# A change to a kernel

A Trainium2 kernel in raw Bass. Each change is traced through the code before it is run; then its result is given, and at the end why.

## The inputs

From the reference program:

~~~python
D_MODEL = 1024
BATCH = 1
SEQ = 2048
DEPTH = 1
CHUNK = 64
HEAD_DIM = 64
EPS = 1e-6
A_HEADS = 8
A_KV_HEADS = 2
A_GROUP = A_HEADS // A_KV_HEADS
WINDOW = 128
WINDOW_CHUNKS = WINDOW // CHUNK
B_HEADS = 8
Q_RANK = 256
KV_RANK = 128
IDX_HEADS = 4
IDX_DIM = 64
TOPK_MAX = 256
B_QBLOCK = 128
D_MIX = A_HEADS * HEAD_DIM + B_HEADS * HEAD_DIM
D_FF = -(-8 * D_MODEL // (3 * 256)) * 256
IN_SIZES = (A_HEADS * HEAD_DIM,
            A_KV_HEADS * HEAD_DIM,
            A_KV_HEADS * HEAD_DIM,
            Q_RANK,
            KV_RANK,
            IDX_DIM,
            IDX_HEADS)
D_IN = sum(IN_SIZES)
kernel_name = "hymba_swa_sink_dsa_alibi_sandwich_adaln"
_drawn_inputs = setup_inputs
def setup_inputs(seed: int = 0) -> dict:
    key = jax.random.key(seed)
    ks = jax.random.split(key, 20)
    f32 = jnp.float32
    def nrm(k, shape, scale):
        return jax.random.normal(k, shape, f32) * scale
    def gain(k, n):
        return 1.0 + 0.05 * jax.random.normal(k, (DEPTH, n), f32)
    return {
        "x": jax.random.normal(ks[0], (BATCH, SEQ, D_MODEL), f32),
        "c": jax.random.normal(ks[1], (BATCH, D_MODEL), f32),
        "w_ada": nrm(ks[2], (DEPTH, D_MODEL, 6 * D_MODEL), 0.5 * D_MODEL ** -0.5),
        "b_ada": nrm(ks[3], (DEPTH, 6 * D_MODEL), 0.01),
        "g_pre_mix": gain(ks[4], D_MODEL),
        "g_post_mix": gain(ks[5], D_MODEL),
        "w_in": nrm(ks[6], (DEPTH, D_MODEL, D_IN), D_MODEL ** -0.5),
        "q_norm_g": gain(ks[7], Q_RANK),
        "kv_norm_g": gain(ks[8], KV_RANK),
        "w_uq": nrm(ks[9], (DEPTH, Q_RANK, B_HEADS * HEAD_DIM), Q_RANK ** -0.5),
        "w_qidx": nrm(ks[10], (DEPTH, Q_RANK, IDX_HEADS * IDX_DIM), Q_RANK ** -0.5),
        "w_ukv": nrm(ks[11], (DEPTH, KV_RANK, 2 * HEAD_DIM), KV_RANK ** -0.5),
        "a_sinks": nrm(ks[12], (DEPTH, A_HEADS), 0.5),
        "w_o": nrm(ks[13], (DEPTH, D_MIX, D_MODEL), D_MIX ** -0.5),
        "g_pre_ffn": gain(ks[14], D_MODEL),
        "g_post_ffn": gain(ks[15], D_MODEL),
        "w_gate_up": nrm(ks[16], (DEPTH, D_MODEL, 2 * D_FF), D_MODEL ** -0.5),
        "w_down": nrm(ks[17], (DEPTH, D_FF, D_MODEL), D_FF ** -0.5),
    }
def setup_inputs(seed=0):
    import zlib
    import numpy as np
    out = dict(_drawn_inputs(seed))
    spreads = {}
    factors = {'g_post_mix': 3.341,
     'kv_norm_g': 4.01,
     'a_sinks': 8.0,
     'g_pre_ffn': 3.076,
     'g_post_ffn': 3.94}
    for name, (base, spread) in spreads.items():
        noise = np.random.default_rng([zlib.crc32(name.encode()), seed]).standard_normal(out[name].shape)
        drawn = base * np.exp(spread * noise) if base else spread * noise
        out[name] = __import__('jax').numpy.asarray(drawn.astype(out[name].dtype))
    for name, factor in factors.items():
        out[name] = (out[name] * factor).astype(out[name].dtype)
    return out
~~~

## The kernel

This version passes the check below. Parts that the changes do not touch are left out, as marked.

~~~python
from contextlib import ExitStack
import concourse.bass as bass
from concourse import mybir
F32 = mybir.dt.float32
F32R = mybir.dt.float32r
BF16 = mybir.dt.bfloat16
F16 = mybir.dt.float16
I32 = mybir.dt.int32
ALU = mybir.AluOpType
ACT = mybir.ActivationFunctionType
AX = mybir.AxisListType
P = 128
D = 1024
T = 2048
# ... lines 15 to 17 left out
HEADS = 8
# ... lines 19 to 26 left out
NB = T // P
# ... lines 28 to 33 left out
BANK = 512
SLOPES = [2.0 ** (-8.0 * (h + 1) / HEADS) for h in range(HEADS)]
# ... lines 36 to 38 left out
class Resident:
    def __init__(self, ctx, nc):
# ... lines 41 to 45 left out
        self.w_uq = sb("w_uq", [P, Q_RANK // P, HEADS * HD])
# ... lines 47 to 51 left out
        self.sink = sb("sink", [P, HEADS])
# ... lines 53 to 56 left out
def modulation(nc, w, shared):
    with ExitStack() as ctx:
# ... lines 59 to 63 left out
        ccol = sb("ccol", [P, KD])
        cth = sb("cth", [P, KD])
        chalf = sb("chalf", [P, KD])
        ones = sb("ones_mod", [P, P])
        cwide = sb("cwide", [P, KD, P])
        wada = sb("wada", [P, NCH, KD, BANK])
        brow = sb("brow", [P, 2 * D])
        gain = sb("gain1", [P, D])
        scale = sb("scale1", [P, D])
        ps = ctx.enter_context(nc.psum_tensor("mod_ps", [P, NCH, BANK], F32))
        c_in = sem("c_in")
        small_in = sem("mod_small_in")
        wada_in = [sem("wada_in%d" % n) for n in range(NCH)]
        c_tanh = sem("c_tanh")
        c_steps = sem("c_steps")
        wide = sem("c_wide")
        prod = sem("mod_prod")
        summed = sem("mod_summed")
        block = ctx.enter_context(nc.Block())
        @block.sync
        def _(sp):
            with nc.allow_non_contiguous_dma(reason="c as one column per 128 channels: 4 KB"):
                sp.dma_start(ccol[:], w["c"].rearrange("a (k p) -> (a p) k", p=P)).then_inc(c_in, 16)
            wa = w["w_ada"].rearrange("(k p) n -> p k n", p=P)
            for n in range(NCH):
                sp.dma_start(wada[:, n], wa[:, :, n * BANK:(n + 1) * BANK]).then_inc(wada_in[n], 16)
                if n == 1:
                    sp.dma_start(brow[:], w["b_ada"][:, 0:2 * D].partition_broadcast(P)).then_inc(small_in, 16)
                    sp.dma_start(gain[:], w["g_pre_mix"].partition_broadcast(P)).then_inc(small_in, 16)
                    sp.dma_start(shared.x_in[:], w["x"][0:P, :]).then_inc(shared.x_loaded, 16)
            done = shared.weights_in
            sp.dma_start(shared.w_uq[:], w["w_uq"].rearrange("(k p) n -> p k n", p=P)).then_inc(done, 16)
            sp.dma_start(shared.w_qi[:], w["w_qidx"].rearrange("(k p) n -> p k n", p=P)).then_inc(done, 16)
            for i in range(2):
                sp.dma_start(shared.w_uk2[:, i * HD:(i + 1) * HD], w["w_ukv"][:, 0:HD]).then_inc(done, 16)
            sp.dma_start(shared.w_uv[:], w["w_ukv"][:, HD:]).then_inc(done, 16)
            sp.dma_start(shared.gq[:], w["q_norm_g"].partition_broadcast(P)).then_inc(done, 16)
            sp.dma_start(shared.gkv[:], w["kv_norm_g"].partition_broadcast(P)).then_inc(done, 16)
            sp.dma_start(shared.sink[:], w["a_sinks"].partition_broadcast(P)).then_inc(done, 16)
            sp.dma_start(shared.w_in[:], w["w_in"].rearrange("(k p) n -> p k n", p=P)
                         ).then_inc(shared.w_in_loaded, 16)
        @block.scalar
        def _(act):
            act.wait_ge(c_in, 16)
            nc.scalar.activation(cth[:], ccol[:], ACT.Tanh, scale=0.5).then_inc(c_tanh, 1)
        @block.vector
        def _(dve):
            nc.vector.memset(ones[:], 1.0).then_inc(c_steps, 1)
            dve.wait_ge(c_in, 16)
            nc.vector.tensor_scalar(chalf[:], ccol[:], 0.5, None, ALU.mult).then_inc(c_steps, 1)
            dve.wait_ge(c_steps, 2)
            dve.wait_ge(c_tanh, 1)
            nc.vector.scalar_tensor_tensor(shared.c_act[:], cth[:], 1.0, chalf[:], ALU.add, ALU.mult
                                           ).then_inc(c_steps, 1)
            dve.wait_ge(c_steps, 3)
            for k in range(KD):
                nc.vector.tensor_scalar(cwide[:, k, :], ones[:], shared.c_act[:, k:k + 1], None, ALU.mult
                                        ).then_inc(wide, 1)
            dve.wait_ge(small_in, 32)
            for n in range(NCH):
                dve.wait_ge(prod, n + 1)
                at = slice((n % 2) * BANK, (n % 2 + 1) * BANK)
                out = shared.pre[:, 1, at] if n < 2 else scale[:, at]
                nc.vector.tensor_tensor(out, ps[:, n, :], brow[:, n * BANK:(n + 1) * BANK], ALU.add
                                        ).then_inc(summed, 1)
            dve.wait_ge(summed, NCH)
            nc.vector.scalar_tensor_tensor(shared.pre[:, 0, :], scale[:], 1.0, gain[:], ALU.add, ALU.mult
                                           ).then_inc(c_steps, 1)
            dve.wait_ge(c_steps, 4)
        @block.tensor
        def _(pe):
            pe.wait_ge(wide, KD)
            for n in range(NCH):
                pe.wait_ge(wada_in[n], 16)
                for k in range(KD):
                    mm = nc.tensor.matmul(ps[:, n, :], cwide[:, k, :], wada[:, n, k, :],
                                          start=(k == 0), stop=(k == KD - 1))
                mm.then_inc(prod, 1)
SEARCH = [("bit", j) for j in range(32)] + [("ties", 0), ("ties", 1), ("bias", 0)]
ON_SCALAR = [("bit", j) for j in range(32)]
# ... lines 144 to 168 stand in the diff
        first = round(n * at / whole)
        at += wt
# ... lines 171 to 194 stand in the diff
GT1, SH2, SC2, GT2 = range(4)
def mixing_steps():
    steps = ([("norm", 0), ("transposes", 0)] + [("proj", 0, c) for c in range(5)]
             + [("queries", "A", 0), ("gains", 0), ("latent", 0), ("latent_up", 0), ("norm", 1)])
    beside = set()
    mods = 0
    vector, scalar = {}, {}
    for b in range(NB):
        if P * (b + 1) > TOPK:
            for all_of, mine in zip((vector, scalar), search_slots(b)):
                for slot, actions in mine.items():
                    all_of.setdefault(slot, []).extend(actions)
    def add(*side):
        steps.extend(side)
        beside.update(side)
    def front_a(b, h):
        add(*{0: [("transposes", b)], 3: [("proj", b, 0)], 4: [("proj", b, 1)], 5: [("proj", b, 2)],
              6: [("proj", b, 3)], 7: [("proj", b, 4)]}.get(h, []))
    def modulate():
        nonlocal mods
        if mods < MOD_STEPS:
            add(("mod", mods))
            mods += 1
    for b in range(2):
        for h in range(HEADS):
            steps.append(("head", "A", b, h, (), ()))
            front_a(b + 1, h)
            if h in (0, 1, 2, 4, 6, 7):
                modulate()
        steps += [("queries", "A", b + 1), ("gains", b + 1), ("latent", b + 1), ("latent_up", b + 1),
                  ("norm", b + 2)]
    for b in range(NB):
        nxt = b + 2 if b + 2 < NB else None
        if nxt:
# ... lines 229 to 252 stand in the diff
    return steps, beside
LAG = {"scalar": {"mod": 0, "mod_rows": 1, "transposes": 0, "proj": 0, "latent": 1, "latent_up": 1, "queries": 1},
       "vector": {"norm": 1, "latent": 2, "latent_up": 2, "queries": 2}}
WORK_USES = {"mod": lambda s: 1, "mod_rows": lambda s: 1, "transposes": lambda s: 2, "proj": lambda s: (s[2] + 1) % 2, "latent": lambda s: 2,
             "latent_up": lambda s: 1, "queries": lambda s: 1,
             "scores": lambda s: IDX_HEADS}
SPLITS = {"latent": 2, "latent_up": 3, "queries": 2}
def engine_order(engine):
    steps, beside = mixing_steps()
    out, late = [], []
    for s in steps:
        lag = LAG[engine].get(s[0], 0)
        if s in beside:
            if lag:
                late.append((lag, s))
            else:
                out.append(s)
            continue
        if s[0] != "head":
            out += [x for _, x in late]
            late = []
        out.append(s)
        late = [(n - 1, x) for n, x in late]
        out += [x for n, x in late if n == 0]
        late = [(n, x) for n, x in late if n > 0]
    return out + [x for _, x in late]
def key_tiles(kind, b):
    if kind == "B":
        return list(range(b + 1))
    return [b - 1, b] if b else [0]
def key_chunks(kind, b):
    cols = P * len(key_tiles(kind, b))
    return [(o, min(BANK, cols - o)) for o in range(0, cols, BANK)]
def key_slots(t):
    if t == 0 or t % 4:
        return t % 4, lambda ap: ap
    return slice(0, 5, 4), lambda ap: ap.unsqueeze(2).to_broadcast([HD, A_KV, 2, P])
class Plan:
    def __init__(self):
        self.steps = mixing_steps()[0]
        self.heads = [s[1:4] for s in self.steps if s[0] == "head"]
        self.head_no = {h: i for i, h in enumerate(self.heads)}
        self.chunk0, self.group0 = [], []
        m = t = 0
        for kind, b, h in self.heads:
            self.chunk0.append(m)
            self.group0.append(t)
            m += len(key_chunks(kind, b))
            t += -(-len(key_tiles(kind, b)) // 4)
        self.chunk0.append(m)
        self.group0.append(t)
        self.work0, self.score0, self.split0 = {}, {}, {}
        u = r = v = 0
        for s in self.steps:
            if s[0] in WORK_USES:
                self.work0[s] = u
                u += WORK_USES[s[0]](s)
            if s[0] == "scores":
                self.score0[s[1:]] = r
                r += IDX_HEADS
            if s[0] in SPLITS:
                self.split0[s] = v
                v += SPLITS[s[0]]
    def last_piece(self, kind, b):
        return self.chunk0[self.head_no[kind, b, HEADS - 1] + 1]
    def groups(self, i):
        tiles = key_tiles(*self.heads[i][0:2])
        return [tiles[j:j + 4] for j in range(0, len(tiles), 4)]
def mixing(nc, w, shared):
    plan = Plan()
    with ExitStack() as ctx:
        def sb(name, shape, dt=F32):
            return ctx.enter_context(nc.sbuf_tensor(name, shape, dt))
        def psum(name, shape):
            return ctx.enter_context(nc.psum_tensor(name, shape, F32))
        def sem(name):
            return ctx.enter_context(nc.semaphore(name))
        w_in, w_uq, w_qi, w_uk2, w_uv = shared.w_in, shared.w_uq, shared.w_qi, shared.w_uk2, shared.w_uv
        pre, gq, gkv, sink, x_in = shared.pre, shared.gq, shared.gkv, shared.sink, shared.x_in
        weights_in, x_loaded = shared.weights_in, shared.x_loaded
# ... lines 333 to 341 left out
        vb = sb("vb", [P, NB, HD])
        q_hi = {"A": sb("qa_hi", [P, HEADS, P], F32R), "B": sb("qb_hi", [P, HEADS, P], F32R)}
        q_lo = {"A": sb("qa_lo", [P, HEADS, P], F32R), "B": sb("qb_lo", [P, HEADS, P], F32R)}
# ... lines 345 to 376 left out
        neg_sink = sb("neg_sink", [P, HEADS])
        exp_sink = sb("exp_sink", [P, 2, HEADS])
        negmax = sb("negmax", [P, 4])
        total = sb("total", [P, 2, HEADS])
        rtotal = sb("rtotal", [P, HEADS])
        o_norm = sb("o_norm", [P, HEADS, HD])
# ... lines 383 to 407 left out
        work_free = sem("work_free")
# ... lines 409 to 415 left out
        piece_full = sem("piece_full")
# ... lines 417 to 422 left out
        bias_ready = sem("bias_ready")
# ... lines 424 to 436 left out
        def bias_of(kind, b, o, n):
            if kind == "A":
# ... lines 439 to 443 left out
        def _(sp):
# ... lines 445 to 449 left out
            for i, (kind, b) in enumerate(OUT_ORDER):
                if kind == "A" and 1 <= b and b + 2 < NB:
                    load_x(b + 2)
                sp.wait_ge(o_copied, i + 1)
                row0 = 0 if kind == "A" else HEADS * HD
                sp.dma_start(
                    w["mixT"][row0:row0 + HEADS * HD, b * P:(b + 1) * P].rearrange("(j p) t -> p j t", p=P),
# ... lines 457 to 460 left out
            sp.wait_ge(o_stored, 16 * 2 * NB)
        @block.gpsimd
        def _(pool):
# ... lines 464 to 478 left out
            def start_pick(b):
                if b > 3:
                    pool.wait_ge(bias_ready, b - 3)
                nc.gpsimd.memset(pick[:], 0).then_inc(pick_ready, 1)
            def move_pick(b, action):
                L = P * (b + 1)
                nth = b // 2 - 1
                if action[0] == "bit" and action[1] == 0:
                    pool.wait_ge(signs_summed, 32 * nth + 1)
                    link(nc.gpsimd.tensor_scalar(positive[:], less_more[:], float(L - 2 * TOPK), None, ALU.is_le))
                    link(nc.gpsimd.tensor_scalar(pick_back[:], positive[:], -1.0, None, ALU.add))
                    link(nc.gpsimd.tensor_scalar(positive[:], positive[:], 2.0, -1.0, ALU.mult, ALU.add))
                    link(nc.gpsimd.tensor_scalar(toward[:], power[:], positive[:], None, ALU.mult))
                    link(nc.gpsimd.tensor_scalar(toward_int[:], power[:], positive[:], None, ALU.mult))
                    nc.gpsimd.tensor_tensor(pick[:], pick_back[:], toward_int[:, 30:31], ALU.add
# ... lines 494 to 496 left out
                if action[0] == "bit":
                    j = action[1]
                    k = 31 - j
                    link(nc.gpsimd.tensor_tensor(pick_next[:], pick[:], toward_int[:, max(k - 1, 0):max(k - 1, 0) + 1],
                                                 ALU.add))
# ... lines 502 to 515 left out
            def modulate():
                pool.wait_ge(mod_copied, 1)
                pool.wait_ge(affine_in, 16 * AFFINE_LOADS)
                link(nc.gpsimd.tensor_tensor(mod_rows[:], mod_rows[:], mod_bias, ALU.add))
                link(nc.gpsimd.tensor_tensor(mod_rows[:], mod_rows[:], mod_gain, ALU.mult))
                nc.gpsimd.tensor_tensor(mod_rows[:], mod_rows[:], mod_add, ALU.add).then_inc(mod_made, 1)
            pool.wait_ge(weights_in, 16 * N_W)
            unshifted = []
            def shift():
                for b in unshifted:
                    pool.wait_ge(h_scaled, b + 1)
                    nc.gpsimd.tensor_tensor(x_in[:], x_in[:], pre[:, 1, :], ALU.add).then_inc(h_ready, 1)
                unshifted.clear()
            for s in plan.steps:
# ... lines 530 to 532 left out
                if s[0] == "scores" and s[2] == 0 and searched_by_scalar(s[1]):
                    start_pick(s[1])
                if s[0] == "head":
                    for b, action in s[5] + tuple(x for x in s[4] if x[1][0] == "above"):
                        move_pick(b, action)
                    shift()
                if s[0:4] == ("head", "B", NB - 1, 4):
                    modulate()
                if s[0] not in ("norm", "gains"):
# ... lines 542 to 548 left out
                for j, width in jobs:
                    link(nc.gpsimd.tensor_scalar(rstd[:, j:j + 1], ssq[:, j:j + 1], 1.0 / width, EPS,
                                                 ALU.mult, ALU.add))
# ... lines 552 to 557 left out
                if s[0] == "norm":
                    unshifted.append(b)
# ... lines 560 to 562 left out
        def _(pe):
# ... lines 564 to 578 left out
            def proj(s):
                _, b, part = s
                c = part // 2
                u = plan.work0["proj", b, 2 * c]
                if part == 0:
                    pe.wait_ge(work_free, plan.work0["transposes", b] + 2)
                    pe.wait_ge(scaled_in, 2 * HEADS)
# ... lines 586 to 592 left out
            def latent(s):
# ... lines 594 to 607 left out
            def latent_up(s):
                b = s[1]
                u = plan.work0[s]
                pe.wait_ge(work_free, plan.work0["latent", b] + 2)
# ... lines 612 to 619 left out
            def queries(s):
# ... lines 621 to 623 left out
                for n in range(4):
                    if kind == "A":
                        pe.wait_ge(work_free, plan.work0["proj", b, 0] + 1)
# ... lines 627 to 645 left out
            def scores(s):
                _, b, c = s
                u = plan.work0[s]
                pe.wait_ge(split_done, plan.split0["latent_up", b] + SPLITS["latent_up"])
                o, n = key_chunks("B", b)[c]
# ... lines 651 to 656 left out
            def piece(i, c):
                kind, b, h = plan.heads[i]
                g = h // (HEADS // A_KV)
                if c == 0 and h == 0:
                    last = ("latent_up", b) if kind == "A" else ("queries", "B", b)
                    pe.wait_ge(split_done, plan.split0[last] + SPLITS[last[0]])
                o, n = key_chunks(kind, b)[c]
# ... lines 664 to 667 left out
                if kind == "B":
# ... lines 669 to 672 left out
                for at, width, keys in spans:
                    out = ps[:, at:at + width]
# ... lines 675 to 688 left out
            def weighted_values(i, g):
# ... lines 690 to 694 left out
                o = OUT_ORDER.index((kind, b))
                if g == 0 and h == 0 and o >= 2:
                    pe.wait_ge(o_copied, o - 1)
                for j, kt in enumerate(tiles):
                    v = vb[:, kt, :] if kind == "B" else va[:, kt % 4, HD * (h // 4):HD * (h // 4 + 1)]
# ... lines 700 to 703 left out
            def turn_output(i):
                kind, b, h = plan.heads[i]
                if h < HEADS - 1:
                    return
                o = OUT_ORDER.index((kind, b))
# ... lines 709 to 713 left out
            def head(i):
                n = len(plan.heads)
                pieces = len(key_chunks(*plan.heads[i][0:2])) if i < n else 0
# ... lines 717 to 731 left out
            for s in plan.steps:
# ... lines 733 to 738 left out
                elif s[0] == "proj":
                    proj(s)
                elif s[0] == "latent":
                    latent(s)
                elif s[0] == "latent_up":
                    latent_up(s)
                elif s[0] == "queries":
                    queries(s)
                elif s[0] == "scores":
                    scores(s)
                elif s[0] == "head":
                    head(i)
                    i += 1
            for j in range(5):
                head(i + j)
        @block.scalar
        def _(act):
# ... lines 756 to 759 left out
            def norm(s):
                b = s[1]
                act.wait_ge(x_loaded, 16 * (b + 1))
                if b:
                    act.wait_ge(lat_rstd, b)
                    act.wait_ge(work_full, plan.work0["proj", b - 1, 4] + 1)
# ... lines 766 to 779 left out
            def turn_mod(s):
# ... lines 781 to 785 left out
                for i, name in enumerate(MOD_GAINS):
# ... lines 787 to 795 left out
            def transposes(s):
                u = plan.work0[s]
                if s[1] >= 5:
                    act.wait_ge(bias_ready, s[1] - 4)
# ... lines 800 to 802 left out
            def proj(s):
# ... lines 804 to 807 left out
                u = plan.work0["proj", b, 2 * c]
                if c == 0:
                    if b:
                        act.wait_ge(lat_ready, 2 * b)
                        act.wait_ge(work_full, plan.work0["queries", "A", b - 1] + 1)
# ... lines 813 to 828 left out
            def latent(s):
# ... lines 830 to 832 left out
                if b >= 4:
                    act.wait_ge(pv_done, plan.group0[plan.head_no["A", b - 3, HEADS - 1] + 1])
                nc.scalar.activation(va[:, b % 4, :], pj[:, C_VA:C_VA + P], ACT.Copy)
                if ("scores", b - 2, 0) in plan.work0:
                    act.wait_ge(relu_used, plan.score0[b - 2, len(key_chunks("B", b - 2)) - 1] + IDX_HEADS)
# ... lines 838 to 843 left out
                slots, twice = key_slots(b)
                nc.scalar.activation(ka[0:HD, :, slots, :], twice(pairs(keys[0:HD, 0:2 * P])), ACT.Copy)
# ... lines 846 to 851 left out
            def latent_up(s):
# ... lines 853 to 868 left out
            def queries(s):
# ... lines 870 to 881 left out
            def scores(s):
# ... lines 883 to 885 left out
                o, n = key_chunks("B", b)[c]
# ... lines 887 to 893 left out
            def exponent(i):
# ... lines 895 to 897 left out
                o = OUT_ORDER.index((kind, b))
                if h == 0 and o >= 2:
                    act.wait_ge(o_scaled, o - 1)
                if kind == "A":
# ... lines 902 to 912 left out
            def copy_output(i):
                kind, b, h = plan.heads[i]
                if h < HEADS - 1:
                    return
                o = OUT_ORDER.index((kind, b))
# ... lines 918 to 921 left out
            def sum_signs(b, action):
                L = P * (b + 1)
                j = action[1]
# ... lines 925 to 930 left out
            def head(i, actions=()):
                n = len(plan.heads)
                groups = len(plan.groups(i - 2)) if 2 <= i < n + 2 else 0
                waiting = list(actions)
# ... lines 935 to 943 left out
                for action in waiting:
                    sum_signs(*action)
# ... lines 946 to 948 left out
            for s in engine_order("scalar"):
# ... lines 950 to 957 left out
                elif s[0] == "proj":
                    proj(s)
                elif s[0] == "latent":
                    latent(s)
                elif s[0] == "latent_up":
                    latent_up(s)
                elif s[0] == "queries":
                    queries(s)
                elif s[0] == "scores":
                    scores(s)
                elif s[0] == "head":
                    head(i, s[5])
                    i += 1
            for j in range(6):
                head(i + j)
        @block.vector
        def _(dve):
# ... lines 975 to 987 left out
            def gains(s):
                b = s[1]
                dve.wait_ge(work_free, plan.work0["proj", b, 4] + 1)
# ... lines 991 to 995 left out
            def latent(s):
                b = s[1]
                dve.wait_ge(raw_ready, RAW_COUNT[s])
                slots, twice = key_slots(b)
                low(ka[HD:P, :, slots, :], twice(raw[HD:P, 0:2, :]), twice(k_hi[HD:P, 0:2, :]))
                low(ki[HD:P, b * P:(b + 1) * P], raw[HD:P, 2, :], k_hi[HD:P, 2, :])
            def latent_up(s):
# ... lines 1003 to 1009 left out
            def queries(s):
                kind = s[1]
                dve.wait_ge(raw_ready, RAW_COUNT[s])
                for r in range(2):
                    low(q_lo[kind][0:HD, r::2, :], raw[r * HD:(r + 1) * HD],
                        q_hi[kind][r * HD:(r + 1) * HD, r::2, :])
            def scores(s):
                _, b, c = s
                r = plan.score0[b, c]
                u = plan.work0[s]
                o, n = key_chunks("B", b)[c]
                for h in range(IDX_HEADS):
                    dve.wait_ge(work_free, u + 1)
                    wh = widx[:, b % 2, h:h + 1]
                    if h == 0:
                        ins = nc.vector.tensor_scalar(score[:, b % 2, o:o + n], relu[:, r % 2, 0:n], wh, None, ALU.mult)
                    else:
                        ins = nc.vector.scalar_tensor_tensor(score[:, b % 2, o:o + n], relu[:, r % 2, 0:n], wh,
                                                             score[:, b % 2, o:o + n], ALU.mult, ALU.add)
                    ins.then_inc(relu_used, 1)
                    r += 1
                    u += 1
                    dve.wait_ge(relu_used, r)
                if c < len(key_chunks("B", b)) - 1:
                    return
                L = P * (b + 1)
                nc.vector.memset(score[0:CHUNK, b % 2, L - CHUNK:L], LOWEST).then_inc(score_ready, 1)
                dve.wait_ge(score_ready, b - 1)
                if not searched_by_scalar(b):
                    link(nc.vector.memset(cand[:], 0))
            def search(b, action, between):
                if action[0] == "bit":
                    threshold_bit(b, action[1], between)
                elif action[0] == "above":
                    count_next(b, between)
                elif action[0] == "ties":
                    ties(b, action[1], between)
                else:
                    mask_bias(b)
            def count_next(b, between):
                L = P * (b + 1)
                nth = b // 2 - 1
                dve.wait_ge(pick_ready, 34 * nth + 33)
                nc.vector.tensor_scalar(above[:, 0:L], score[:, b % 2, 0:L], pick[:].bitcast(F32), None,
                                        ALU.is_ge, ALU.add, accum_out=less_more[:]).then_inc(pick_counted, 1)
                dve.wait_ge(pick_counted, nth + 1)
                between(3)
            def threshold_bit(b, j, between):
                L = P * (b + 1)
                link(nc.vector.tensor_scalar(above[:, 0:L], score[:, b % 2, 0:L], cand[:].bitcast(F32), None,
                                             ALU.is_ge, ALU.add, accum_out=count[:]), between, 1)
                bit = -1.0 if j == 0 else 2.0 ** (31 - j)
                following = 0 if j == 31 else 1 << (30 - j)
                link(nc.vector.tensor_scalar(reject[:], count[:], float(TOPK), bit, ALU.is_lt, ALU.mult),
                     between, 2)
                link(nc.vector.scalar_tensor_tensor(cand[:], cand[:], following, reject[:],
                                                    ALU.bitwise_xor, ALU.bitwise_xor), between)
            def ties(b, part, between):
                L = P * (b + 1)
                thr = (pick if searched_by_scalar(b) else cand)[:].bitcast(F32)
                if part == 0:
                    if searched_by_scalar(b):
                        dve.wait_ge(pick_ready, 34 * (b // 2))
                    if b + 3 < NB:
                        dve.wait_ge(x_ssq, b + 4)
                    else:
                        dve.wait_ge(lat_ssq, NB)
                    nc.vector.tensor_scalar(equal[:, 0:L], score[:, b % 2, 0:L], thr, None, ALU.is_equal)
                    between(1)
                    link(nc.vector.tensor_scalar(above[:, 0:L], score[:, b % 2, 0:L], thr, None,
                                                 ALU.is_lt, ALU.add, accum_out=count[:]), between, 2)
                    link(nc.vector.tensor_tensor_scan(rank[:, 0:L], equal[:, 0:L], equal[:, 0:L], 0.0,
                                                      ALU.add, ALU.max))
                    link(nc.vector.scalar_tensor_tensor(need[:], rank[:, L - 1:L], float(TOPK - L), count[:],
                                                        ALU.add, ALU.add), between)
                    return
                link(nc.vector.scalar_tensor_tensor(equal[:, 0:L], rank[:, 0:L], need[:], equal[:, 0:L],
                                                    ALU.is_gt, ALU.mult), between, 1)
                link(nc.vector.tensor_tensor(above[:, 0:L], above[:, 0:L], equal[:, 0:L], ALU.add), between)
            def mask_bias(b):
                L = P * (b + 1)
                dve.wait_ge(piece_read, plan.last_piece("B", b - 1))
                nc.vector.scalar_tensor_tensor(bias_b[:, 0:L], above[:, 0:L], -BIG, ndist[:, T - L:],
                                               ALU.mult, ALU.add).then_inc(bias_ready, 1)
            def logits(i, c):
                kind, b, h = plan.heads[i]
                pieces = len(key_chunks(kind, b))
                o, n = key_chunks(kind, b)[c]
                m = plan.chunk0[i] + c
                if c == 0 and i >= 4:
                    dve.wait_ge(pv_done, plan.group0[i - 3])
                if c == 0 and h == 0 and kind == "B" and b >= 2:
                    dve.wait_ge(bias_ready, b - 1)
                if c:
                    dve.wait_ge(piece_read, m)
                dve.wait_ge(piece_full, m + 1)
                least = mx[:, i % 2, c - 1:c] if c else neg_sink[:, h:h + 1] if kind == "A" else -LOWEST
                into = negmax[:, i % 4:i % 4 + 1] if c == pieces - 1 else mx[:, i % 2, c:c + 1]
                nc.vector.tensor_tensor_reduce(logit[:, i % 4, o:o + n], lbank[m % 2][:, 0:n], bias_of(kind, b, o, n),
                                               scale=-SLOPES[h], scalar=least, op0=ALU.add, op1=ALU.min,
                                               accum_out=into).then_inc(piece_read, 1)
            def scale_output(i):
                kind, b, h = plan.heads[i]
                if h < HEADS - 1:
                    return
                o = OUT_ORDER.index((kind, b))
                dve.wait_ge(pv_done, plan.group0[i + 1])
                sums = total[:, o % 2, :]
                if kind == "A":
                    link(nc.vector.tensor_tensor(sums, sums, exp_sink[:, o % 2, :], ALU.add))
                link(nc.vector.reciprocal(rtotal[:], sums))
                if o:
                    dve.wait_ge(o_turned, o)
                nc.vector.tensor_tensor(o_norm[:], obank[o % 2][:].rearrange("p (h d) -> p h d", d=HD),
                                        rtotal[:].unsqueeze(2).to_broadcast([P, HEADS, HD]),
                                        ALU.mult).then_inc(o_scaled, 1)
            def own_work(i, pieces, begin, end):
                for part in range(begin, end):
                    if part < pieces:
                        logits(i, part)
                    elif i >= 4:
                        scale_output(i - 4)
            def head(i, kind, b, h, actions):
                pieces = len(key_chunks(kind, b))
                last = [x for x in actions if x[1][0] == "bias"]
                actions = [x for x in actions if x[1][0] != "bias"]
                parts = pieces + 1
                done = 0
                def between(third):
                    nonlocal done
                    upto = parts * (3 * k + third) // (3 * len(actions))
                    own_work(i, pieces, done, upto)
                    done = upto
                for k, (n, action) in enumerate(actions):
                    search(n, action, between)
                own_work(i, pieces, done, parts)
                for n, action in last:
                    search(n, action, lambda third: None)
            dve.wait_ge(weights_in, 16 * N_W)
            for t in (*q_lo.values(), qi_lo):
                nc.vector.memset(t[HD:P, :, :].bitcast(F32), 0.0).then_inc(consts, 1)
            nc.vector.tensor_scalar(neg_sink[:], sink[:], -1.0, None, ALU.mult).then_inc(consts, 1)
            for h in range(HEADS):
                mine = w_uq[:, :, h * HD:(h + 1) * HD]
                nc.vector.tensor_scalar(mine, mine, 1.0 / SLOPES[h], None, ALU.mult).then_inc(scaled_in, 1)
            dve.wait_ge(dist_made, 2)
            dist = score[:, 0, :]
            link(nc.vector.tensor_scalar(logit[:, 0, 0:T], dist, -1.0, None, ALU.mult))
            link(nc.vector.tensor_tensor(dist, dist, logit[:, 0, 0:T], ALU.min))
            nc.vector.tensor_copy(ndist[:], dist).then_inc(consts, 1)
            link(nc.vector.tensor_copy(bias_a[:], dist[:, T - 2 * P:]))
            link(nc.vector.tensor_copy(bias_b[:, 0:2 * P], dist[:, T - 2 * P:]))
            nc.vector.memset(bias_a[CHUNK:P, 0:P], -BIG).then_inc(consts, 1)
            nc.vector.memset(bias_a[0:CHUNK, 0:CHUNK], -BIG).then_inc(consts, 1)
            nc.vector.memset(bias_a[0:CHUNK, 2 * P - CHUNK:], -BIG).then_inc(consts, 1)
            nc.vector.memset(bias_b[0:CHUNK, 2 * P - CHUNK:2 * P], -BIG).then_inc(consts, 1)
            dve.wait_ge(shared.w_in_loaded, 16)
            for h in range(HEADS):
                mine = w_in[:, :, h * HD:(h + 1) * HD]
                nc.vector.tensor_scalar(mine, mine, 1.0 / SLOPES[h], None, ALU.mult).then_inc(scaled_in, 1)
            dve.wait_ge(consts, N_CONST)
            i = 0
            for s in engine_order("vector"):
                if s[0] == "norm":
                    norm(s)
                elif s[0] == "gains":
                    gains(s)
                elif s[0] == "latent":
                    latent(s)
                elif s[0] == "latent_up":
                    latent_up(s)
                elif s[0] == "queries":
                    queries(s)
                elif s[0] == "scores":
                    scores(s)
                elif s[0] == "head":
                    head(i, *s[1:5])
# ... lines 1187 to 1196 left out
OUT_ORDER = [("A", 0), ("A", 1)] + [o for b in range(NB) for o in (("A", b + 2), ("B", b)) if o[1] < NB]
AFFINE_LOADS = 2 + sum(g is not None for g in MOD_GAINS)
N_CONST = 9
def project_output(nc, w):
    with ExitStack() as ctx:
# ... lines 1202 to 1248 left out
        def _(sp):
# ... lines 1250 to 1275 left out
            for i, r in enumerate((GT1, SC2, SH2)):
# ... lines 1277 to 1281 left out
            with sp.Fori(1, NB // 2 - 1) as j:
                for s in range(2):
                    tile(j, s, True)
            for s in range(2):
                tile(NB // 2 - 1, s, False)
            for s in range(2):
                store_h2T(NB - 2 + s, s)
            for s in range(2):
                sp.wait_ge(x1_stored[s], 16 * NB // 2)
                sp.wait_ge(h2T_stored[s], 16 + 16 * NB // 2)
        @block.gpsimd
        def _(pool):
            nc.gpsimd.memset(ident[:], 0.0).then_inc(pool_step, 1)
            for j, v in enumerate((-0.5, 1.0 / D, EPS)):
# ... lines 1296 to 1299 left out
            with pool.Fori(0, NB // 2) as j:
                for s in range(2):
                    for i in range(2):
# ... lines 1303 to 1308 left out
                        nc.gpsimd.tensor_tensor(root, root, cols[:, 2:3], ALU.add).then_inc(pool_step, 1)
# ... lines 1310 to 1312 left out
        def _(pe):
# ... lines 1314 to 1341 left out
            with pe.Fori(1, NB // 2) as j:
                for s in range(2):
                    tile(j, s)
            for s in range(2):
                turn(NB - 2 + s, s)
        @block.scalar
        def _(act):
# ... lines 1349 to 1381 left out
            with act.Fori(1, NB // 2 - 1) as j:
                for s in range(2):
                    tile(j, s, True)
            for s in range(2):
                tile(NB // 2 - 1, s, s == 0)
            for s in range(2):
                copy_turned(NB - 2 + s, NB // 2, s)
        @block.vector
        def _(dve):
# ... lines 1391 to 1394 left out
            def tile(j, s, more):
# ... lines 1396 to 1406 left out
                nc.vector.tensor_tensor(x1[:, s], x1[:, s], x[:, s], ALU.add).then_inc(x1_made, 1)
# ... lines 1408 to 1411 left out
                nc.vector.tensor_tensor(h2[:, s], h2[:, s], rows[:, 2, :], ALU.add).then_inc(h2_made, 1)
# ... lines 1413 to 1420 left out
            with dve.Fori(1, NB // 2 - 1) as j:
                for s in range(2):
                    tile(j, s, True)
            for s in range(2):
                tile(NB // 2 - 1, s, s == 0)
def ffn(nc, w):
    HALF = D // 2
# ... lines 1428 to 1430 left out
    with ExitStack() as ctx:
# ... lines 1432 to 1546 left out
        def _(pool):
            for j, v in enumerate((-0.5, 1.0 / D, EPS)):
                nc.gpsimd.memset(cols[:, j, :], v).then_inc(pool_step, 1)
            pool.wait_ge(pool_step, 3)
            def roots(c):
                pool.wait_ge(square_done, (c + 1) * 2 * TPC)
                nc.gpsimd.tensor_tensor(rstd[:], ssq[:, 0, :], ssq[:, 1, :], ALU.add).then_inc(pool_step, 1)
# ... lines 1554 to 1556 left out
                nc.gpsimd.tensor_tensor(rstd[:], rstd[:], cols[:, 2, :], ALU.add).then_inc(pool_step, 1)
# ... lines 1558 to 1562 left out
        def _(pe):
            def up_product(c, j, s, which):
                n = 2 * j + which
                bank = (gbank, ubank)[which][s]
                pe.wait_ge(panel_ready, c * PANELS + n + 1)
                pe.wait_ge((gated, act_made)[which], c * KF + j + 1)
                for k in range(KD):
                    wh, wl = p_hi[:, which, k * P:(k + 1) * P], p_lo[:, which, k * P:(k + 1) * P]
# ... lines 1571 to 1588 left out
            def chunk(c, first, last):
                with pe.Fori(0, KF // 2) as jj:
                    pe.wait_ge(x_split, 2 * (c + 1))
                    for s in range(2):
                        for which in range(2):
                            up_product(c, jj * 2 + s, s, which)
# ... lines 1595 to 1602 left out
        def _(act):
# ... lines 1604 to 1617 left out
            def up_step(c, j, s):
# ... lines 1619 to 1621 left out
                for which in range(2):
                    panel_high_part(c, j + 1, which)
# ... lines 1624 to 1666 left out
        def _(dve):
# ... lines 1668 to 1679 left out
            def up_step(c, j, s):
                dve.wait_ge(tanh_done, c * KF + j + 1)
                dve.wait_ge(act_ready, c * KF + j + 1)
                nc.vector.scalar_tensor_tensor(act32[:, s], th[:, s], 1.0, gbank[s][:], ALU.add, ALU.mult
# ... lines 1684 to 1694 left out
            def tail_tile(c, t):
# ... lines 1696 to 1700 left out
                for half, src in enumerate((first_half[:, t, :], dbank[t][:])):
                    at = slice(half * HALF, (half + 1) * HALF)
                    nc.vector.scalar_tensor_tensor(out[:, s, at], src, rstd[:, t:t + 1], row[:, at],
# ... lines 1704 to 1706 left out
                nc.vector.tensor_tensor(out[:, s], out[:, s], x1[:, s], ALU.add).then_inc(out_made, 1)
# ... lines 1708 to 1763 left out
~~~

## The check

Each version is built for the chip and then run in the instruction-level simulator with its race detector on. The run must end, and the outputs must be finite and agree with the reference within bounds. A version can fail by a data race, a semaphore race, a deadlock, NaN or inf, wrong values, a read of memory that it has not written, or a refusal by the build. The simulator fills memory that was never written with NaN and refuses most reads of bytes that still belong to an earlier tile.

## Change 1, to the kernel above

~~~diff
--- before.py
+++ after.py
@@ -144,25 +144,28 @@
 AFTER_SCALAR = [("above", 0), ("ties", 0), ("ties", 1), ("bias", 0)]
 def searched_by_scalar(b):
     return b % 2 == 1
-def vector_weight(b, slot):
-    it, kind, h = slot
-    scoring = it + 2 < NB and h <= 3
-    if kind == "A":
-        return (0.0 if it == b - 2 else 1.0 if h == 3 else 4.5) if scoring else 3.0
-    room = 0.5 + 0.41 * (it + 1)
-    if it + 3 < NB and h in (2, 4, 6):
-        room -= 1.0
-    if it == b - 2 and b > 2:
-        room -= {5: 2.0, 6: 100.0, 7: 100.0}.get(h, 0.0)
-    return max(room, 0.0)
-def scalar_weight(b, slot):
-    it, kind, h = slot
-    if kind == "A":
-        return 0.0 if it == b - 2 and h <= 3 else 1.8
-    room = 0.5 + 0.3 * (it + 1)
+BOTH_KINDS = [("A", 0), ("A", 1), ("A", 2), ("B", 0), ("A", 3), ("B", 1), ("A", 4), ("B", 2),
+              ("A", 5), ("B", 3), ("A", 6), ("B", 4), ("A", 7), ("B", 5), ("B", 6), ("B", 7)]
+def slots_of(it):
+    return BOTH_KINDS if it + 2 < NB else [("B", h) for h in range(HEADS)]
+SCORED = 3
+def vector_weight(b, it, at, kind):
+    both = it + 2 < NB
+    if both and at < SCORED:
+        if it == b - 2:
+            return 0.0
+        return 3.5 if at == 2 or b < 4 else 0.0
+    if both and it == b - 2 and at == 15 and b > 3:
+        return 0.0
+    return 2.5 if kind == "A" else 0.5 + 0.3 * (it + 1)
+def scalar_weight(b, it, at, kind):
+    both = it + 2 < NB
+    if both and at < SCORED and it == b - 2:
+        return 0.0
+    room = 1.8 if kind == "A" else 0.5 + 0.25 * (it + 1)
     if it + 3 < NB:
-        room -= {1: 2.5, 3: 2.5, 4: 1.0, 5: 2.5}.get(h, 0.0)
-    return max(room, 0.3)
+        room -= {1: 2.5, 8: 1.5, 11: 3.0, 13: 2.5, 14: 2.5}.get(at, 0.0)
+    return max(room, 0.2)
 def spread(weights, n):
     whole, at, out = sum(weights), 0.0, []
     for wt in weights:
@@ -171,24 +174,22 @@
         out.append(range(first, round(n * at / whole)))
     return out
 def search_slots(b):
-    slots = []
-    for it in (b - 2, b - 1):
-        if it + 2 < NB:
-            slots += [(it, "A", h) for h in range(HEADS)]
-        slots += [(it, "B", h) for h in range(HEADS)]
+    slots = [(it, at, kind, h) for it in (b - 2, b - 1) for at, (kind, h) in enumerate(slots_of(it))]
+    after = [(b, at, kind, h) for at, (kind, h) in enumerate(slots_of(b))][0:2] if b + 2 < NB else []
     vector, scalar = {}, {}
-    if searched_by_scalar(b):
-        wts = [scalar_weight(b, slot) for slot in slots[:-3]]
-        for slot, r in zip(slots, spread(wts, len(ON_SCALAR))):
-            scalar[slot] = [(b, ON_SCALAR[n]) for n in r]
-        for slot, action in zip(slots[-3:] + slots[-1:], AFTER_SCALAR):
-            vector.setdefault(slot, []).append((b, action))
+    actions = AFTER_SCALAR if searched_by_scalar(b) else SEARCH[-3:]
+    if after:
+        closing = slots[-(len(actions) - 2):] + after
     else:
-        wts = [vector_weight(b, slot) for slot in slots[:-2]]
-        for slot, r in zip(slots, spread(wts, len(SEARCH) - 3)):
-            vector[slot] = [(b, SEARCH[n]) for n in r]
-        for slot, action in zip(slots[-2:] + slots[-1:], SEARCH[-3:]):
-            vector.setdefault(slot, []).append((b, action))
+        closing = slots[-(len(actions) - 1):] + slots[-1:]
+    bits = slots[0:slots.index(closing[0])]
+    weight, per_slot, which = ((scalar_weight, scalar, ON_SCALAR) if searched_by_scalar(b) else
+                               (vector_weight, vector, SEARCH[:-3]))
+    wts = [weight(b, it, at, kind) for it, at, kind, h in bits]
+    for (it, at, kind, h), r in zip(bits, spread(wts, len(which))):
+        per_slot[it, kind, h] = [(b, which[n]) for n in r]
+    for (it, at, kind, h), action in zip(closing, actions):
+        vector.setdefault((it, kind, h), []).append((b, action))
     return vector, scalar
 MOD_STEPS = 4 * D // P
 MOD_GAINS = ("g_post_mix", None, "g_pre_ffn", "g_post_ffn")
@@ -229,24 +230,22 @@
             steps.append(("scores", nxt, 0))
         else:
             steps.append(("queries", "B", b))
-        for h in range(HEADS if nxt else 0):
-            at = (b, "A", h)
-            steps.append(("head", "A", nxt, h, tuple(vector.get(at, ())), tuple(scalar.get(at, ()))))
+        if nxt:
+            add(("queries", "B", b))
+        for at, (kind, h) in enumerate(slots_of(b)):
+            slot = (b, kind, h)
+            steps.append(("head", kind, nxt if kind == "A" else b, h, tuple(vector.get(slot, ())),
+                          tuple(scalar.get(slot, ()))))
+            if nxt and at + 1 < len(key_chunks("B", nxt)):
+                add(("scores", nxt, at + 1))
             if b + 3 < NB:
-                front_a(b + 3, h)
-            if h + 1 < len(key_chunks("B", nxt)):
-                add(("scores", nxt, h + 1))
-            if h == 2:
-                add(("queries", "B", b))
-        for h in range(HEADS):
-            at = (b, "B", h)
-            steps.append(("head", "B", b, h, tuple(vector.get(at, ())), tuple(scalar.get(at, ()))))
-            if b + 3 < NB:
-                add(*{0: [("queries", "A", b + 3), ("gains", b + 3)], 2: [("latent", b + 3)],
-                      4: [("latent_up", b + 3)]}.get(h, []))
-            if b + 4 < NB and h == 4:
+                n = b + 3
+                add(*{3: [("transposes", n)], 4: [("proj", n, 0)], 5: [("proj", n, 1)], 6: [("proj", n, 2)],
+                      7: [("proj", n, 3)], 8: [("proj", n, 4)], 9: [("gains", n)], 10: [("latent", n)],
+                      12: [("latent_up", n)], 13: [("queries", "A", n)]}.get(at, []))
+            if b + 4 < NB and at == 11:
                 add(("norm", b + 4))
-            if (h == 5 and b < 4) or b in (NB - 3, NB - 2):
+            if kind == "B" and ((h == 5 and b < 4) or b in (NB - 3, NB - 2)):
                 modulate()
             if b == NB - 1 and h == 0:
                 add(("mod_rows",))
~~~

### Trace

1. The hunks, in order.
   - Hunk 1 replaces `vector_weight`/`scalar_weight` and adds `BOTH_KINDS`, `slots_of` and `SCORED`. It places search actions on `score`, `above`, `cand` and `pick`.
   - Hunk 2 rewrites `search_slots`. The closing actions (ties, bias) may fall in the first two slots of iteration b. This touches `above`, `equal`, `rank`, `need`, `bias_b` and `bias_ready`.
   - Hunk 3 interleaves A and B heads in 16 slots. It moves `queries B` before head 0. Block n=b+3 gets transposes at 3, proj at 4-8, gains 9, latent 10, latent_up 12 and `queries A` 13. Norm goes to 11, and `mod` follows B heads. This touches the work banks, `work_free`, `split_done`, `obank` and `total`.

2. Do interleaved heads break the two output banks? The A(b+2) output has o=2b+2 and B(b) has o=2b+3, so the slots are o%2 = 0 and 1. A7 sits at slot 12 and B7 at 15, so completion still follows `OUT_ORDER`. `pe.wait_ge(o_copied, o - 1)` makes B(b) wait for outputs 0..2b+1, which include B(b-1), the previous owner of its bank. `act.wait_ge(o_scaled, o - 1)` does the same for `total`. For b=13, A15 is 28 and B13 is 29; then come B14 at 30 and B15 at 31. The banks hold.

3. Does a mask survive until its bias action? Take b=5, scalar-searched. The four actions fall on (4, at 14), (4, at 15), (5,A,0) and (5,A,1). Between `ties` 0 and the bias, `above` must not be overwritten by the bits of b=6. For b=6, slot at 15 of it=4 has weight 0, and slots 0 and 1 of it=5 return 0.0. In `spread`, a zero weight gives an empty range, since both ends are the same rounding. b=4 follows the same rule. b=2 has no searched predecessor. `scores(b+2,0)` overwrites `score[:, b%2]` in iteration b, but `ties` 1 and the bias read `rank`, `equal`, `need`, `above` and `ndist`, not `score`. No overwrite.

4. Does the later bias hang the pool? `start_pick(7)` waits `bias_ready` 4, the bias of 5, at the scores step of iteration 5. The vector engine reaches that bias in head (5,A,1). Scalar bits of 7 begin no earlier than slot 3, since the first three weights are 0, so neither engine needs the new pick first. `transposes(b+3)` at slot 3 waits `bias_ready` b-1, the bias at slot 1. For b=15 the closing slots are B14 heads 5, 6, 7 and 7 again, and the bias comes after own work there. No cycle.

5. Mod count: 12 in the first two blocks, 4 at B h=5 for b<4, 8 for b=13 and 8 for b=14. That makes 32 = `MOD_STEPS`.

6. Does each engine take the work banks in plan order? `Plan.work0` numbers uses in step order. `engine_order("scalar")` delays `queries` by one head (`"queries": 1`) and `mod` by none (`"mod": 0`). Slot at=13 is ("B", 5). For b=0..3 the code first does `add(... 13: [("queries", "A", n)])`, then `if kind == "B" and ((h == 5 and b < 4) ...: modulate()`. So at b=0 the steps read: head B5, queries A 3, mod 12, head B6.

7. Running `engine_order("scalar")` there: head B5 is emitted, and the pending latent_up(3) is released. `queries A 3` goes to `late` with lag 1. `mod 12` is appended at once. Then come head B6 and the queries step. The scalar order is mod, B6, queries; the PE order and numbering are queries=u, mod=u+1. In the earlier schedule latent_up sat at h=4 and was released after head 5 before the mod, so no inversion arose. Slots 0 to 2 hold scores after the released queries B, in order, and slot 12 holds only latent_up.

8. What follows from the inversion? `dve.wait_ge(work_free, u + 1)` in `scores` and PE waits such as `plan.work0["transposes", b] + 2` treat `work_free` as a cumulative count in plan order. After the scalar engine handles mod, the count reaches u+1 although use u (queries A) is unread. The generic PE wait for a free bank and the bank indexing are in lines left out. If the banks rotate by two, the next use, u+2, is `("scores", 3, 0)` and returns to the bank of u. Its free-bank condition, u+1, is met by mod's release.

9. Does another wait force scalar queries A before those scores? PE `scores` waits `split_done` through latent_up(3). Vector runs latent_up after head 14 (lag 2), before its own queries low parts, so this does not imply queries A. Between lie PE heads 14 and 15. The scalar engine takes groups two heads behind (`plan.groups(i - 2)`), so its head 14 finishes the groups of head 12 before queries A. PE drains over five extra heads, which suggests values three or more heads behind; its exact line is left out. Groups up to 12 would not order queries. No printed line closes it.

10. A second place: `piece` at A h=0 waits `last = ("latent_up", b)`. In the loop, `queries A` now follows latent_up, so its two `split_done` counts lie beyond that threshold. The wait no longer covers `q_hi["A"]`/`q_lo["A"]`. A chain may remain: PE queries B follows four scores uses, scalar relu reuse waits `relu_used`, and vector does the low part before its scores. That chain rests on `work_free` counts, and some of its lines are left out. This point is possible rather than certain.

11. Weighing: masks, output banks, pick and mod counts close. The overtaking of `queries A` by `mod` at slot 13 for b=0..3 leaves a PSUM work bank that PE may rewrite while the scalar read is unordered, and the A-head query read has lost its direct wait. Neither shape stops progress, since counts still reach their totals. The forecast is a data race on the work bank or the A query tiles, reported before any value comparison.

Verdict before the run: it fails with a data race (chance of passing: 14 in 100).

### Result

The version failed with a data race.

~~~text
PsumBankConflict: PSUM bank conflict (core 0): Activation READ(work0) and the earlier PE WRITE(work0) both use PSUM bank 0, partitions 0-31, and nothing orders them: the earlier instruction is PE instruction #508 and engine Activation is only synchronized with PE instructions through #501.
Prior Instruction I-2898 :  PE Matmult wait:S[work_free]>=53 out=[dt.float32@work0_set:[[512, 128], [1, 512]]] in=[dt.float32r@ki_set:[[2048, 128], [1, 512]], dt.float32r@qi_hi_set:[[512, 128], [1, 128]]] start_tensor_calc=True stop_tensor_calc=False tile_size=(128, 128) tile_position=(0, 0) 
Current Instruction I-10026 : ACT Activation wait:S[piece_full]>=29 out=[dt.float32r@qa_hi_set:[[1024, 64], [256, 4], [1, 128]]] in=[dt.float32@work0_set:[[512, 64], [1, 512]], 0, 0.125, 0] func=ActivationFunctionType.Copy 
~~~

## Trying a fix

Steps 6 and 7: `mod` 12 overtakes `queries A` 3 on the scalar engine, so PE's `work_free` 53 admits a scores matmul into `work0` before the activation writing `qa_hi` has read it. Placing `mod` after B6 restores order. Step 10's missing query wait is mended too.

~~~diff
--- before.py
+++ after.py
@@ -246,5 +246,5 @@
             if b + 4 < NB and at == 11:
                 add(("norm", b + 4))
-            if kind == "B" and ((h == 5 and b < 4) or b in (NB - 3, NB - 2)):
+            if kind == "B" and ((h == 6 and b < 4) or b in (NB - 3, NB - 2)):
                 modulate()
             if b == NB - 1 and h == 0:
@@ -658,5 +658,5 @@
                 g = h // (HEADS // A_KV)
                 if c == 0 and h == 0:
-                    last = ("latent_up", b) if kind == "A" else ("queries", "B", b)
+                    last = max(("latent_up", b), ("queries", kind, b), key=plan.split0.get)
                     pe.wait_ge(split_done, plan.split0[last] + SPLITS[last[0]])
                 o, n = key_chunks(kind, b)[c]
~~~

After B6 the scalar order releases `queries A` before `mod`, matching `Plan.work0`; the mod count stays 32. The `piece` wait now takes the later split, covering A queries from block 3 on. Vector reaches those after slot 15, before PE's next A head needs them, so no cycle shows. Left-out waits on scratch tiles written under the old schedule remain the main risk, since the first race may hide another. Chance of passing: 73 in 100.

The patched version failed with a data race.

~~~text
RaceCondition: Single-core race (core 0)
WRITE(above) without proper synchronization with prior op READ(above) which is DVE instruction #338, but this WRITE is only synchronized with DVE instructions through #335.
Prior Instruction I-13908 : DVE TensorScalarPtr wait:S[piece_read]>=48 out=[dt.float32@bias_b_set:[[2048, 128], [1, 384]]] in=[dt.uint8@above_set:[[2048, 128], [1, 384]], -1267650600228229400000000000000, dt.float16@ndist_set+1664:[[2048, 128], [1, 384]]] op0=AluOpType.mult reverse0=False op1=AluOpType.add reverse1=False apply_transpose=False is_tensor_scalar_addr=False is_scalar_tensor_tensor=True is_tensor_tensor_scan=False negate_second_output=False  update:S[bias_ready]++1
[cut]
~~~

### A second try, on top of the first

The work-bank race is gone; another race, which it hid, now shows. The message's prior operation is block 2's `mask_bias`: 384 columns, reading `above` as DVE #338. The current write is cut; synchronization reaches only #335. Change 1 puts that bias at slot 1 of iteration 2. Block 4 has 640 columns, so its second and last `scores` chunk runs after slot 0, leaving no later `relu_used` wait. The first bit of block 4 falls at slot 3 or later, and `threshold_bit` writes `above` before its logits reach `bias_ready`; this is likely the cut write. Biases 3 and 4 have the same gap. The new closing slots in `search_slots` set this off. A completion wait is needed before any rewrite; `mask_bias` is the common place, where block b makes the count b - 1.

~~~diff
--- before.py
+++ after.py
@@ -1091,4 +1091,5 @@
                 nc.vector.scalar_tensor_tensor(bias_b[:, 0:L], above[:, 0:L], -BIG, ndist[:, T - L:],
                                                ALU.mult, ALU.add).then_inc(bias_ready, 1)
+                dve.wait_ge(bias_ready, b - 1)
             def logits(i, c):
                 kind, b, h = plan.heads[i]
~~~

Biases start at block 2 and run in order, so count b - 1 is exactly this instruction's completion, and every later `above` write comes after it. The vector engine waits only for its own issued instruction, so no cycle or extra increment arises. The same wait covers `bias_b` before later reads. A further left-out scratch conflict from the moved ties or queries is the remaining risk, though the printed waits for these shapes recount cleanly. Chance of passing: 77 in 100.

The patched version passed the check.

The run confirms that both reported races are gone; the patched version was not run on a chip. It cures them without undoing the new schedule. The second try names biases 3 and 4 but passes over bias 5, in whose iteration block 7 is scored, also in two chunks; the wait covers it too. Which write met the bias's read is inferred, since the second message is cut there. The changed `piece` wait, tested by no run alone, is not proven necessary. It ties each A block's start to its query split, and the vector engine gives up running on past an unfinished bias.

## Why change 1 failed

A cumulative semaphore names a use only if releases follow the numbering. Counting `WORK_USES` shows it: 39 uses precede the second loop, queries A of block 3 is use 52, mod 53, and scores(3,0) starts at 54. Two rotating banks are inferred from left-out lines. Before the change, latent_up was added after head B4 and released after head B5, before the mod.

The second rule: program order on the vector engine does not show that a read has completed. Before the change the bias closed the iteration, and the next block's `scores` waits on `relu_used` stood between it and the next bits. The wait on `bias_ready` supplies that order. The runs show this second fault as an order that the race detector misses; they do not show that a chip would give wrong values by it.

A chip would be harmed by the first fault: the query product can be overwritten before it is read. The Trainium skill's PSUM page also says that two engines on one bank and quadrant at once raise a collision and can return wrong data.

The trace in hindsight. The forecast of a data race on the work bank was right, and steps 6 to 8 decided it. Step 8 assumed rotation by two banks from left-out lines, and step 9 guessed at the PE drain; the result fits the first and shows that PE was not held back.

Step 11's claim that the masks close was too strong. Step 3 correctly kept new bits off the slots between ties and bias, but it checked placement alone. It never asked what makes the bias's read of `above` complete before the first bit after it, and the second run found that gap once the first race was gone.

Step 10's doubt about the `latent_up` threshold remains open. The patched version waits for the queries directly, and no run reported a race on the query tiles. The chain that the step suggests through scores and `relu_used` can be called no more than likely, because some of its lines are left out.

To carry over. When a schedule change moves steps that share rotating PSUM banks under one cumulative semaphore, apply each engine's lags and check that the releasing engine handles the uses in the order in which they are numbered. When it moves the last reader of a buffer, check also which wait now stands between that read and the next write, on the same engine too.
